# Earlier loading of the first gating group and later completion of the first norm's last tiles, at the boundary between the v projection and the gMLP group loop

A Trainium2 kernel in raw Bass, reviewed for correctness before it was run.

## The reference

~~~python
import jax, jax.numpy as jnp
from jax import lax
import numpy as np
D_MODEL = 1024
BATCH = 1
SEQ = 1024
DEPTH = 2
CHUNK = 64
N_MIXERS = 2
EPS = 1e-6
SGU_BLOCK = 128
GMLP_HIDDEN = 2 * D_MODEL
SGU_GROUPS = 8
SGU_GROUP_DIM = GMLP_HIDDEN // SGU_GROUPS
N_HEADS = 16
HEAD_DIM = D_MODEL // N_HEADS
LEFT_CHUNKS = 8
BAND = (LEFT_CHUNKS + 1) * CHUNK
REL_MIN = -(CHUNK - 1)
REL_MAX = 128
N_REL = REL_MAX - REL_MIN + 1
D_FF = -(-(8 * D_MODEL) // (3 * 256)) * 256
N_A = (DEPTH + 1) // 2
N_B = DEPTH // 2
kernel_name = "hybrid_gmlp_chunkattn_trunk"
def rms_norm(x, g):
    xf = x.astype(jnp.float32)
    y = xf * lax.rsqrt(jnp.mean(xf * xf, axis=-1, keepdims=True) + EPS)
    return (y * g.astype(jnp.float32)).astype(x.dtype)
def gmlp_mixer(h, w_in, v_gain, w_s, b_s, w_out):
    bsz, seq, _ = h.shape
    uv = jax.nn.gelu(h @ w_in)
    u, v = jnp.split(uv, 2, axis=-1)
    v = rms_norm(v, v_gain)
    nb = seq // SGU_BLOCK
    v = v.reshape(bsz, nb, SGU_BLOCK, SGU_GROUPS, SGU_GROUP_DIM)
    pos = jnp.arange(SGU_BLOCK)
    mask = (pos[None, :] // CHUNK) <= (pos[:, None] // CHUNK)
    w = w_s * mask.astype(w_s.dtype)[None]
    v = jnp.einsum('gpq,bnqgc->bnpgc', w, v) + b_s.T[None, None, :, :, None]
    y = u * v.reshape(bsz, seq, GMLP_HIDDEN)
    return y @ w_out
def chunk_attention(h, w_qkv, rel_bias, w_out):
    bsz, seq, _ = h.shape
    nc = seq // CHUNK
    qkv = (h @ w_qkv).reshape(bsz, seq, 3, N_HEADS, HEAD_DIM)
    q, k, v = qkv[:, :, 0], qkv[:, :, 1], qkv[:, :, 2]
    pad = LEFT_CHUNKS * CHUNK
    kp = jnp.pad(k, ((0, 0), (pad, 0), (0, 0), (0, 0)))
    vp = jnp.pad(v, ((0, 0), (pad, 0), (0, 0), (0, 0)))
    qi = jnp.arange(CHUNK)[:, None]
    kj = jnp.arange(BAND)[None, :]
    rel_idx = jnp.clip(qi - (kj - pad), REL_MIN, REL_MAX) - REL_MIN
    bias = rel_bias[:, rel_idx].astype(jnp.float32)
    scale = HEAD_DIM ** -0.5
    def one_chunk(c):
        start = c * CHUNK
        qc = lax.dynamic_slice_in_dim(q, start, CHUNK, axis=1)
        kc = lax.dynamic_slice_in_dim(kp, start, BAND, axis=1)
        vc = lax.dynamic_slice_in_dim(vp, start, BAND, axis=1)
        s = jnp.einsum('bqhd,bkhd->bhqk', qc, kc).astype(jnp.float32) * scale + bias
        valid = kj >= pad - start
        s = jnp.where(valid[None, None], s, -jnp.inf)
        p = jax.nn.softmax(s, axis=-1).astype(vc.dtype)
        return jnp.einsum('bhqk,bkhd->bqhd', p, vc)
    o = lax.map(one_chunk, jnp.arange(nc))
    o = jnp.moveaxis(o, 0, 1).reshape(bsz, seq, N_HEADS * HEAD_DIM)
    return o @ w_out
def swiglu(h, w_gate, w_up, w_down):
    return (jax.nn.silu(h @ w_gate) * (h @ w_up)) @ w_down
def setup_inputs(seed: int = 0) -> dict:
    key = jax.random.key(seed)
    ks = jax.random.split(key, 16)
    f32 = jnp.float32
    def nrm(k, shape, scale):
        return jax.random.normal(k, shape, f32) * scale
    return {
        "x": jax.random.normal(ks[0], (BATCH, SEQ, D_MODEL), f32),
        "norm_mix_g": 1.0 + nrm(ks[1], (DEPTH, D_MODEL), 0.05),
        "norm_ffn_g": 1.0 + nrm(ks[2], (DEPTH, D_MODEL), 0.05),
        "final_g": 1.0 + nrm(ks[3], (D_MODEL,), 0.05),
        "a_w_in": nrm(ks[4], (N_A, D_MODEL, 2 * GMLP_HIDDEN), D_MODEL ** -0.5),
        "a_v_gain": 1.0 + nrm(ks[5], (N_A, GMLP_HIDDEN), 0.05),
        "a_w_s": nrm(ks[6], (N_A, SGU_GROUPS, SGU_BLOCK, SGU_BLOCK), 0.5 * SGU_BLOCK ** -0.5),
        "a_b_s": 1.0 + nrm(ks[7], (N_A, SGU_GROUPS, SGU_BLOCK), 0.1),
        "a_w_out": nrm(ks[8], (N_A, GMLP_HIDDEN, D_MODEL), GMLP_HIDDEN ** -0.5),
        "b_w_qkv": nrm(ks[9], (N_B, D_MODEL, 3 * N_HEADS * HEAD_DIM), D_MODEL ** -0.5),
        "b_rel_bias": nrm(ks[10], (N_B, N_HEADS, N_REL), 0.5),
        "b_w_out": nrm(ks[11], (N_B, N_HEADS * HEAD_DIM, D_MODEL), (N_HEADS * HEAD_DIM) ** -0.5),
        "ffn_w_gate": nrm(ks[12], (DEPTH, D_MODEL, D_FF), D_MODEL ** -0.5),
        "ffn_w_up": nrm(ks[13], (DEPTH, D_MODEL, D_FF), D_MODEL ** -0.5),
        "ffn_w_down": nrm(ks[14], (DEPTH, D_FF, D_MODEL), D_FF ** -0.5),
    }
def reference(x, norm_mix_g, norm_ffn_g, final_g, a_w_in, a_v_gain, a_w_s, a_b_s,
              a_w_out, b_w_qkv, b_rel_bias, b_w_out, ffn_w_gate, ffn_w_up, ffn_w_down):
    for i in range(DEPTH):
        j = i // N_MIXERS
        hn = rms_norm(x, norm_mix_g[i])
        if i % N_MIXERS == 0:
            x = x + gmlp_mixer(hn, a_w_in[j], a_v_gain[j], a_w_s[j], a_b_s[j], a_w_out[j])
        else:
            x = x + chunk_attention(hn, b_w_qkv[j], b_rel_bias[j], b_w_out[j])
        hn = rms_norm(x, norm_ffn_g[i])
        x = x + swiglu(hn, ffn_w_gate[i], ffn_w_up[i], ffn_w_down[i])
    return rms_norm(x, final_g)
_drawn_inputs = setup_inputs
def setup_inputs(seed=0):
    import zlib
    import numpy as np
    out = dict(_drawn_inputs(seed))
    spreads = {}
    factors = {'a_v_gain': 4.039}
    for name, (base, spread) in spreads.items():
        noise = np.random.default_rng([zlib.crc32(name.encode()), seed]).standard_normal(out[name].shape)
        drawn = base * np.exp(spread * noise) if base else spread * noise
        out[name] = __import__('jax').numpy.asarray(drawn.astype(out[name].dtype))
    for name, factor in factors.items():
        out[name] = (out[name] * factor).astype(out[name].dtype)
    return out
~~~

## The kernel before

This version passed the check below.

Parts that the change does not touch are left out, as marked.

~~~python
from contextlib import ExitStack
import math
import concourse.bass as bass
from concourse import mybir
F32 = mybir.dt.float32
F32R = mybir.dt.float32r
ALU = mybir.AluOpType
ACT = mybir.ActivationFunctionType
P = 128
SEQ = 1024
D = 1024
KT = D // P
HALF = SEQ // 2
NH2 = SEQ // HALF
UNIT = 1024
CHUNK = 64
EPS = 1e-6
GMLP = 2 * D
GROUPS = 8
GDIM = GMLP // GROUPS
BLOCKS = SEQ // P
CB = GMLP // 512
HEADS = 16
HD = D // HEADS
PAIRS = HEADS // 2
LEFT = 8 * CHUNK // P
WIN = (LEFT + 1) * P
N_REL = 192
SHIFT = P
SPLIT = 512 - SHIFT
REV = WIN + P - 1
MASKED = -1e30
D_FF = 2816
CHUNKS = D_FF // (2 * P)
RAW = 2
KB = 1024
U_V = CB * 4
U_G = GROUPS * 4
U_B = PAIRS * 4
B_V, B_G = 0, U_V
B_B = B_G + U_G
UNITS = B_B + U_B
BLOCK = 512
F_BLOCKS = 8
MADE = {op: n + 1 for n, op in enumerate([
    "hi A11", "hi A12", "sum S1", "lo A11", "sum S3", "lo A12", "sum S2", "hi S3", "hi S2", "sum S4", "lo S2",
    "hi S1", "lo S3", "hi S4", "lo S1", "hi A22", "lo S4", "lo A22"])}
GROUP = len(MADE)
LAST = {op: GROUP + n + 1 for n, op in enumerate([
    "hi A11", "hi A12", "sum S1", "lo A11", "sum S3", "lo A12", "sum S2", "hi S3", "hi S2", "sum S4", "lo S2",
    "lo S3", "hi A22", "lo A22", "hi d0", "lo d0", "hi d1", "lo d1", "hi S1", "lo S1", "hi S4", "lo S4"])}
SLOT = {"A11": 0, "A12": 1, "S2": 2, "S3": 3, "S1": 4, "S4": 5, "A22": 6}
PROD = {op: n + 1 for n, op in enumerate(["A11", "A12", "S2", "S3", "S1", "A22", "S4"])}
PROD_LAST = {op: n + 1 for n, op in enumerate([(0, "A11"), (0, "A12"), (0, "S2"), (0, "S3"), (1, "A11"), (1, "A12"),
                                               (0, "A22"), (1, "S3"), (1, "S2"), (1, "A22"), (0, "S1"), (1, "S1"),
                                               (0, "S4"), (1, "S4")])}
ORDER = ["A11", "A12", "S2", "S3", "S1", "A22", "S4"]
MIDDLE = {op: n + 1 for n, op in enumerate(["sum S1", "lo A11", "sum S3", "lo A12", "sum S2", "sum S4", "lo S2", "lo S3",
                                            "lo S1", "lo A22", "lo S4"])}
MID = len(MIDDLE)
MID_MADE = 20 + GROUP
DOWN_RIGHT = {"A11": "B11", "A12": "B21", "S2": "T2", "S3": "T3", "S1": "T1", "A22": "T4", "S4": "B22"}
DOWN_TO = {"A11": (0, 0), "A12": (0, 0), "S2": (1, 0), "S3": (1, 1), "S1": (1, 1), "A22": (1, 0), "S4": (0, 1)}
HI_ORDER = ["B11", "B22", "B21", "T1", "T3", "T2", "T4"]
HI_LATE = ["B11", "B22", "T1", "T3", "T2", "B21", "T4"]
D_SUMS = 28
LATE = CHUNKS - 2
# ... lines 68 to 84 left out
N_PROD, N_SNAP, N_CADD = Count(12, 14), Count(4, 6), Count(4, 6)
MADE_SECOND, MADE_LAST = 20, middle(LATE, AT_D_LATE, MID, MID_MADE + MID)
# ... lines 87 to 95 left out
def trunk(nc, x_t, gains, v_gain, w_s_t, b_s, rel_rev, ident_d, w_units, f_blocks, f_down, out_t):
    v_scratch = nc.dram_tensor("v_scratch", [BLOCKS, P, GMLP], F32).ap()
    rel_scratch_t = nc.dram_tensor("rel_scratch", [HEADS, REV], F32)
    rel_scratch = rel_scratch_t.ap()
    with ExitStack() as ctx:
        def sb(name, at, shape, dt=F32):
            return nc.alloc_sbuf_tensor_at(name, shape, dt, offset=at)
        def sem(name):
            return ctx.enter_context(nc.semaphore(name))
        bank = [ctx.enter_context(nc.psum_tensor(f"bank{i}", [P, 512], F32)) for i in range(4)]
        scores = ctx.enter_context(nc.psum_tensor("scores", [P, 1024], F32))
        probs_t = ctx.enter_context(nc.psum_tensor("probs_t", [P, 1024], F32))
# ... lines 108 to 130 left out
        RIGHT = ["B11", "B21", "T2", "T3", "T1", "B22", "T4"]
# ... lines 132 to 140 left out
        F_AT = 35 * KB + 112 * KB
# ... lines 142 to 188 left out
        PT = 5 * KB
# ... lines 190 to 268 left out
        NORMS = ["load", "G", "F1", "B", "F2"]
# ... lines 270 to 299 left out
        N_FULL, N_HN = [0, 16, 48, 64], [16, 32, 60, 76]
        FFN_NORMS = (1, 3)
# ... lines 302 to 318 left out
        H_PART = {"B11": (0, 0), "B22": (1, 1), "T4": (0, 1), "B21": (1, 0)}
# ... lines 320 to 330 left out
        for pair in range(PAIRS):
# ... lines 332 to 338 left out
            else:
                order[pair] += out_events("out0", 0, KT) + [(("out1", n), 2 + n % 2) for n in range(KT)]
        plan = [(pair, event, b) for pair in order for event, b in order[pair]]
        number = {(pair, event): n for n, (pair, event, b) in enumerate(plan)}
        before = {(pair, event): max([m for m in range(n) if plan[m][2] == b], default=-1)
                  for n, (pair, event, b) in enumerate(plan)}
        bank_of = {(pair, event): bank[b] for pair, event, b in plan}
        P_BODY = len(order[1])
        def by_pair(table, it, event):
            if isinstance(it, int):
                return table[it, event]
            assert all(table[pair, event] == table[1, event] + (pair - 1) * P_BODY for pair in range(1, PAIRS - 1))
            return it * P_BODY + (table[1, event] - P_BODY)
        def p_number(it, what, i=0):
            return by_pair(number, it, (what, i))
# ... lines 354 to 360 left out
        NEXT_Q = [{4: (0,), 6: (1,), 8: (2,), 10: (3,), 12: (4,), 13: (5, 6), 14: (7,)}, {16: (0, 1), 17: (2,), 18: (3, 4), 19: (5,)}]
        LAG = 3
        STEPS = 16 + LAG + 1
# ... lines 364 to 381 left out
        @block.sync
        def _(sp):
            def unit(u, r, split):
                ge(sp, w_split, split)
                src = w_units[u] if isinstance(u, int) else w_units[bass.ds(u, 1), :, :].rearrange("u p n -> (u p) n")
                sp.dma_start(raw[r][:, :], src).then_inc(raw_in[r], 16)
            def load_x(h, ks):
                for k in ks:
                    sp.dma_start(x[:, k, toks(h)], x_t[k][:, toks(h)]).then_inc(x_in[h][k], 16)
            load_x(0, range(1))
            unit(0, 0, 0)
            sp.dma_start(gain[:, :, :], gains).then_inc(gain_in, 16)
            load_x(0, range(1, 4))
            unit(1, 1, 0)
            load_x(0, range(4, KT))
            sp.dma_start(ident[:, :], ident_d).then_inc(small_in, 16)
            sp.dma_start(vgain[:, :], v_gain).then_inc(small_in, 16)
            sp.dma_start(rel, rel_rev).then_inc(rel_in, 16)
            load_x(1, range(KT))
            for u in range(RAW, 3 * RAW):
                unit(u, u % RAW, 2 * u - 2 * RAW + 2)
            sp.wait_ge(rel_padded, 3)
            sp.dma_start(rel_scratch, rel_pad).then_inc(rel_out, 16)
            def units(lo, hi):
                with sp.Fori(lo // RAW, hi // RAW) as j:
                    for r in range(RAW):
                        unit(j * RAW + r, r, j * (2 * RAW) + (2 * r - 2 * RAW + 2))
            def ffn(i, units_before, d_free):
                s = hid[("F1", "F2")[i]]
                def block(it, n, b):
                    u = it * F_BLOCKS + (i * CHUNKS * F_BLOCKS + n)
                    src = f_blocks[u] if isinstance(u, int) else f_blocks[bass.ds(u, 1), :, :].rearrange("u p n -> (u p) n")
                    sp.dma_start(raw_block[b][:, :], src).then_inc(s.block_in[b], 16)
                def d_units(it):
                    u = it + i * CHUNKS
                    src = f_down[u] if isinstance(u, int) else f_down[bass.ds(u, 1), :, :, :].rearrange("u p f n -> (u p) f n")
                    sp.dma_start(d_raw[:, :, :], src).then_inc(s.d_in, 16)
                sp.wait_ge(w_split, 2 * units_before - 2)
# ... lines 420 to 457 left out
                def chunk(it):
                    gate_up(it, 0, lambda op: middle(it, AT_G0 - 1, MID, MID_MADE + MIDDLE[op]), order)
                    down_blocks(it - 1, lambda op: middle(it, AT_G0, MID, MID_MADE + MIDDLE[op]))
                    gate_up(it, 1, lambda op: middle(it, AT_D, MID, MID_MADE + MIDDLE[op]), order)
                gate_up(1, 1, lambda op: MADE_SECOND + MADE[op], first_order)
                with sp.Fori(2, LATE) as it:
                    chunk(it)
                chunk(LATE)
                down_blocks(LATE, lambda op: middle(LATE, AT_G1, MID, MID_MADE + MIDDLE[op]))
                gate_up(CHUNKS - 1, 0, lambda op: middle(LATE, AT_D_LATE, MID, MID_MADE + MIDDLE[op]), order)
                gate_up(CHUNKS - 1, 1, lambda op: MADE_LAST + MADE[op], first_order)
# ... lines 469 to 471 left out
            units(3 * RAW, B_B)
            ffn(0, B_B, lambda: sp.wait_ge(hid["G"].down, 16 * GROUPS))
            sp.wait_ge(hid["F1"].made, MADE_LAST + LAST["lo S4"])
            for r in range(RAW):
                unit(B_B + r, r, 0)
            units(B_B + RAW, UNITS)
            ffn(1, UNITS, lambda: sp.wait_ge(p_done, p_number(PAIRS - 1, "out1", 7) + 1))
            for k in range(KT):
                sp.wait_ge(y_pool, k + 1)
                sp.dma_start(out_t[k][:, toks(0)], x[:, k, toks(0)]).then_inc(y_out, 16)
            for k in range(KT):
                sp.wait_ge(y_full, k + 1)
                sp.dma_start(out_t[k][:, toks(1)], x[:, k, toks(1)]).then_inc(y_out, 16)
            sp.wait_ge(y_out, 16 * NH2 * KT)
        @block.gpsimd
        def _(pool):
# ... lines 488 to 509 left out
            def used_g(it, s):
                if isinstance(it, int) and s < 3:
                    pool.wait_ge(v_used, 3 * (CB - 1) + s + 1)
                elif isinstance(it, int):
                    pool.wait_ge(v_done, CB * BLOCKS)
                elif s < 2:
                    pool.wait_ge(hid["G"].mm, it * 4 + (s - 1))
# ... lines 517 to 690 left out
            ffn("F2")
            pool.wait_ge(sq_done, 8 * (NH2 * 4) + 8)
            for k in range(KT):
                pool.tensor_scalar(x[:, k, toks(0)], x[:, k, toks(0)], gain[:, 4, k:k + 1], None, ALU.mult
# ... lines 695 to 700 left out
        def _(pe):
# ... lines 702 to 712 left out
            def hn_block(t, k):
                rows = slice(t % 4 * P, (t % 4 + 1) * P)
                return hn_hi(t // 4, k)[:, rows], hn_lo(t // 4, k)[:, rows]
            def project(outs, slot, unit, h, norm, signal=None, hooks=(), each=False):
                pe.wait_ge(w_split, (unit + (len(outs) - 1)) * 2 + 2)
                for k in range(KT):
                    pe.wait_ge(hn_done, N_HN[norm] + tile_index(norm, h, k) + 1)
# ... lines 720 to 725 left out
            def mean(n, h):
                pe.wait_ge(acc_done, 7 * (NH2 * n + h) + 7)
                for t in range(HALF // P):
                    mm = pe.matmul(mean_bank(n, h)[:, t:t + 1], tmp[0][:, t * P:(t + 1) * P], ones[:, 0:1], start=True, stop=True)
                mm.then_inc(mean_done, 1)
            def spread(n, h):
                pe.wait_ge(diag_done, NH2 * n + h + 1)
                for t in range(HALF // P):
                    cols = slice(t * P, (t + 1) * P)
                    mm = pe.matmul(spread_bank(n, h)[:, cols], ones[:, :], rstd[h][:, cols], start=True, stop=True)
                mm.then_inc(rstd_done, 1)
            def v_block(it, first, last):
                for th in range(NH2):
                    for j in range(4):
# ... lines 740 to 754 left out
                        for kk in range(2):
                            k = 2 * j + kk
                            pe.wait_ge(hn_done, 8 * th + k + 1)
                            for t in range(4 * th, 4 * th + 4):
# ... lines 759 to 761 left out
                                product(bank[t][:, :], hn_block(t, k), w(j, kk * 512, kk * 512 + 512),
                                        k == 0, k == KT - 1, v_done if k == KT - 1 else v_used if end else None)
            def hidden(name, u0, per, it, last, norm, event, hi, lo, hooks):
                s = hid[name]
                def make(j):
# ... lines 767 to 776 left out
                def down(h, ahead=0):
                    pe.wait_ge(v_gelu, CB * BLOCKS)
                    if h == 0:
                        pe.wait_ge(w_split, (it * per + (u0 + per - 1)) * 2 + 2)
# ... lines 781 to 808 left out
            def gmlp_event(it, h, f, s, hooks):
                start = isinstance(it, int) and it == 0 and h == 0
                def u(f):
                    pe.wait_ge(v_gelu, (CB - 1) * BLOCKS + 2 * f + 2)
                    if not start:
                        pe.wait_ge(s.act, it * 4 + (2 * h + f))
# ... lines 815 to 817 left out
                elif f == 0:
                    u(0)
                    u(1)
                pe.wait_ge(v_gelu, CB * BLOCKS)
                pe.wait_ge(vs_lo, it * 8 + (4 * h + 4))
                pe.wait_ge(ws_lo_done, it + 1)
# ... lines 824 to 829 left out
            def ffn(name, norm):
# ... lines 831 to 835 left out
                def tiles(out, slot, right, start, stop, ks=range(4), waits=None):
                    for k in ks:
                        if waits is not None:
                            pe.wait_ge(hn_done, base + waits(k))
                        tile(out, slot, right, k, start and k == ks[0], stop and k == 3, s.prod if k == 3 else None)
# ... lines 841 to 1019 left out
            def fill(it, what, i=0):
                ge(pe, p_read, by_pair(before, it, (what, i)) + 1)
                return p_bank(it, what, i)
            def part(it, what, h, k, unit, slot):
                if k == 0:
                    fill(it, what, h)
                    pe.wait_ge(w_split, unit * 2 + 2)
                product(p_bank(it, what, h)[:, :], w(slot, k * P, (k + 1) * P), hn(h, k), k == 0, k == KT - 1,
                        p_done if k == KT - 1 else None)
# ... lines 1029 to 1075 left out
            def attention(it, first, last):
# ... lines 1077 to 1087 left out
                for m in range(STEPS):
# ... lines 1089 to 1108 left out
                    for n in (OUT0_LAST if last else OUT0).get(m, ()):
# ... lines 1110 to 1112 left out
                        out_product(it, "out0", n, 3 if last else 0)
                if not last:
                    for k in range(6, KT):
                        part(it, "q", 1, k, u + 3, 3)
                    return
                pe.wait_ge(o_lo_done, it * 2 + 2)
                for n in range(KT):
# ... lines 1120 to 1122 left out
                    if n == 3:
                        spread(3, 0)
            repeat(pe, CB, v_block)
            def gmlp(it, first, last):
                hidden("G", B_G, 4, it, last, 0, gmlp_event, y_hi, y_lo, {})
# ... lines 1128 to 1135 left out
        def _(act):
            def square(n, h, k):
                x_final(act, n, h, k)
                halves = NH2 * n + h
                if k == 0:
                    ge(act, mean_done, halves)
# ... lines 1142 to 1146 left out
            def std(n, h):
                act.wait_ge(mean_done, NH2 * n + h + 1)
                act.activation(std_col[:, :], mean_bank(n, h)[:, 0:HALF // P], ACT.Sqrt, bias=eps[:, 0:1], scale=1.0 / D
                               ).then_inc(std_done, 1)
            def copy_rstd(n, h):
                act.wait_ge(rstd_done, NH2 * n + h + 1)
                act.activation(rstd[h][:, :], spread_bank(n, h)[:, :], ACT.Copy).then_inc(rstd_copied, 1)
            def squares(n, h, lo=0):
                for k in range(lo, KT):
                    square(n, h, k)
            def hi_tiles(n, h, lo=0, hi=KT):
                for k in range(lo, hi if n < 4 else 0):
                    act.wait_ge(hn_full, N_FULL[n] + tile_index(n, h, k) + 1)
                    act.activation(part_hi(n, h, k), hn_full_at(n, h, k), ACT.Copy).then_inc(hn_hi_done, 1)
            def last_half(event_3):
                squares(1, 0)
                std(1, 0)
                event_3()
                hi_tiles(1, 0, 0, 6)
            vst = [atmp[0], atmp[1], full[0], full[1]]
            def v_block(it, first, last):
                for t in range(BLOCKS):
                    r = t % 4
                    if first and t == 4:
                        std(0, 1)
                        copy_rstd(0, 0)
                        copy_rstd(0, 1)
                    if first and t % 4 == 0:
                        act.wait_ge(inv_col, t // 4 + 1)
                    if last and t == 4:
                        hi_tiles(0, 0)
                    act.wait_ge(v_done, it * 8 + (t + 1))
                    ge(act, v_ssq, it * 8 + (t - 3))
                    if not (first and t < 4):
                        act.wait_ge(v_out[r], it * 32 + 16 * (t // 4))
                    act.activation(vst[r][:, :], bank[t][:, :], ACT.Gelu_apprx_tanh, scale=rstd_v[:, t:t + 1]).then_inc(v_gelu, 1)
                    act.wait_ge(v_gelu, it * 8 + (t + 1))
                    dst = v_scratch[t][:, it * 512:(it + 1) * 512] if isinstance(it, int) \
                        else v_scratch[t][:, bass.ds(it * 512, 512)]
                    act.dma_start(dst, vst[r][:, :]).then_inc(v_out[r], 16)
                if first:
                    hi_tiles(0, 1, 0, 4)
            def load_v(g, h):
                cols = slice(g * GDIM, (g + 1) * GDIM) if isinstance(g, int) else bass.ds(g * GDIM, GDIM)
                act.dma_start(v_raw[h][:, :, :], v_scratch[4 * h:4 * h + 4, :, cols].rearrange("t p n -> p t n")
                              ).then_inc(v_in[h], 16)
            def load_ws(g):
                if isinstance(g, int):
                    w_src, b_src = w_s_t[g], b_s[g:g + 1, :]
                else:
                    w_src = w_s_t[bass.ds(g, 1), :, :].rearrange("g q p -> (g q) p")
                    b_src = b_s[bass.ds(g, 1), :]
                act.dma_start(ws_raw[:, :], w_src).then_inc(ws_in, 16)
                act.dma_start(bs[:, :], b_src.broadcast_to([P, P])).then_inc(ws_in, 16)
            def hi_of_event(s, it, j, dst):
                act.wait_ge(s.full, it * 4 + (j + 1))
                h, f = divmod(j, 2)
                act.activation(dst[:, f, toks(h)], full[f][:, :], ACT.Copy).then_inc(s.hi, 1)
            def v_his(it, h):
                act.wait_ge(v_in[h], (it + 1) * 16)
                ge(act, hid["G"].mm, it * 4 + (2 * h - 2))
                for t in range(4):
                    act.activation(v_hi[h][:, t, :], v_raw[h][:, t, :], ACT.Copy,
                                   scale=rv[:, 4 * h + t:4 * h + t + 1]).then_inc(vs_hi, 1)
            def gmlp(it, first, last):
                s = hid["G"]
                if not last:
                    for h in range(NH2):
                        act.wait_ge(vs_lo, it * 8 + (4 * h + 4))
                        load_v(it + 1, h)
                act.wait_ge(ws_masked, it + 1)
                ge(act, s.mm, it * 4)
                act.activation(ws_hi, ws_raw[:, :], ACT.Copy).then_inc(ws_hi_done, 1)
                def event(j):
                    f = j % 2
                    act.wait_ge(u_done, it * 4 + (j + 1))
                    ge(act, s.full, it * 4 + (j - 1))
                    act.activation(atmp[f][:, :], u_bank(isinstance(it, int) and it == 0 and j < 2, f)[:, :], ACT.Gelu_apprx_tanh
                                   ).then_inc(s.act, 1)
                    hi_of_event(s, it, j, y_hi)
                    if f == 1 and not last:
                        v_his(it + 1, j // 2)
                for j in range(3):
                    event(j)
                if last:
                    last_half(lambda: event(3))
                    return
                event(3)
                act.wait_ge(ws_lo_done, it + 1)
                load_ws(it + 1)
            def ffn(name, n):
                w = hid[name]
                def snap(src, dst):
                    act.activation(dst[:, :], src[:, :], ACT.Copy).then_inc(w.snap, 1)
                def silu(src, dst):
                    act.activation(dst[:, :], src, ACT.Silu).then_inc(w.act, 1)
                def right_high(it, name):
                    part = {"B11": 1, "B22": 2, "B21": 4 if isinstance(it, int) and it == LATE else 3}.get(name)
                    if part:
                        act.wait_ge(w.full, it * 4 + part)
                    else:
                        act.wait_ge(w.t_full, it * 4 - 4 + {"T1": 1, "T3": 2, "T2": 3, "T4": 4}[name])
# ... lines 1249 to 1264 left out
                def first_chunk():
                    for i in range(4):
                        act.wait_ge(w.prod, i + 1)
                        act.activation(held[:, i, :], bank[i][:, :], ACT.Copy).then_inc(w.snap, 1)
                    hi_tiles(n, 0, 6, KT)
                    squares(n, 1)
                    act.wait_ge(w.prod, 5)
# ... lines 1272 to 1418 left out
            def attention(it, first, last):
# ... lines 1420 to 1438 left out
                if first:
                    load_bias(0)
                    query_hi(-1, 0)
                    key_hi(0)
                    hi_tiles(2, 1)
                    query_hi(0, 1, "q first")
                else:
                    key_hi(0)
                key_hi(1)
                for m in range(STEPS):
# ... lines 1449 to 1467 left out
                    if m in (1, 3):
                        p_hi_part(it, "vt", m // 2, v2_part(m // 2, False), by_head(p_bank(it, "vt", m // 2)))
                    if m == 16 and not last:
                        load_bias(it + 1)
                    if m in (8, 12, 16, 19):
                        o_move((m - 7) // 4)
                    if m in (12, 19):
                        act.wait_ge(o_added, it * 8 + (4 if m == 12 else 8))
                        if m == 19 or not first:
                            act.wait_ge(p_done, p_number(it, "out0" if m == 19 else "out1p", 7) + 1)
                        act.activation(flipped(o_hi[:, :]), tiled(o_full[:, :]), ACT.Copy).then_inc(o_hi_done, 1)
                    if m == 14 and not last:
                        query_hi(it, 0)
                    if m >= 13 and last:
                        square(3, 0, m - 13)
                if not last:
                    query_hi(it, 1)
                else:
                    squares(3, 0, 7)
                    std(3, 0)
                    hi_tiles(3, 0, 0, 6)
            act.wait_ge(consts, 1)
            act.wait_ge(gain_in, 16)
            for h in range(NH2):
                for k in range(KT):
                    act.wait_ge(x_in[h][k], 16)
                    act.activation(hn_hi(h, k), x[:, k, toks(h)], ACT.Copy, scale=gain[:, 0, k:k + 1]).then_inc(hn_hi_done, 1)
                    square(0, h, k)
                    if (h, k) == (1, 2):
                        std(0, 0)
            repeat(act, CB, v_block)
            act.wait_ge(v_sum, CB)
            act.activation(rv[:, :], ssq[:, :], ACT.Sqrt, bias=eps[:, 0:1], scale=1.0 / GMLP).then_inc(rv_std, 1)
            for r in range(4):
                act.wait_ge(v_out[r], 2 * CB * 16)
            act.wait_ge(rel_out, 16)
            for h in range(NH2):
                load_v(0, h)
            load_ws(0)
            hi_tiles(0, 1, 4)
            act.wait_ge(rv_done, 1)
            for h in range(NH2):
                v_his(0, h)
            repeat(act, GROUPS, gmlp)
            ffn("F1", 1)
            repeat(act, PAIRS, attention)
            ffn("F2", 3)
        @block.vector
        def _(dve):
            def add_squares(n, h, k):
                base = 7 * (NH2 * n + h)
                dve.wait_ge(sq_done, 8 * (NH2 * n + h) + k + 1)
                ge(dve, acc_done, base + k - 1)
                dve.tensor_tensor(tmp[0][:, :], tmp[0][:, :], square_buffer(k)[:, :], ALU.add).then_inc(acc_done, 1)
            def inverse(n, h):
                dve.wait_ge(std_done, NH2 * n + h + 1)
                col = rstd_col[:, :] if n else rstd_v[:, 4 * h:4 * h + 4]
                dve.reciprocal(col, std_col[:, :]).then_inc(inv_col, 1)
                dve.wait_ge(inv_col, NH2 * n + h + 1)
                dve.tensor_tensor(tiled(rstd[h][:, :]), ident[:, None, :].broadcast_to([P, HALF // P, P]),
                                  col[:, :, None].broadcast_to([P, HALF // P, P]), ALU.mult).then_inc(diag_done, 1)
            def rstd_in(n, h):
                if n == 0:
                    dve.wait_ge(rstd_copied, h + 1)
                    return rstd[h][:, :]
                dve.wait_ge(rstd_done, NH2 * n + h + 1)
                return norm_bank[:, :]
            def tile_full(n, h, k):
                dve.scalar_tensor_tensor(hn_full_at(n, h, k), x[:, k, toks(h)], gain[:, n, k:k + 1], rstd_in(n, h),
                                         ALU.mult, ALU.mult).then_inc(hn_full, 1)
            def tile_lo(n, h, k):
                dve.wait_ge(hn_hi_done, N_HN[n] + tile_index(n, h, k) + 1)
                dve.tensor_tensor(part_lo(n, h, k), hn_full_at(n, h, k), r32(part_hi(n, h, k)), ALU.subtract).then_inc(hn_done, 1)
            def tiles(n, h, ks=range(KT)):
                for k in ks:
                    tile_full(n, h, k)
                    if k > ks[0]:
                        tile_lo(n, h, k - 1)
                tile_lo(n, h, ks[-1])
            def sum_squares(n, h, add=lambda k: None):
                for k in range(KT + 1):
                    if k < KT:
# ... lines 1550 to 1552 left out
            def tile_ops(n, h):
                ops = [lambda: tile_full(n, h, 0)]
                for k in range(1, KT):
                    ops.append(lambda k=k: tile_full(n, h, k))
                    ops.append(lambda k=k: tile_lo(n, h, k - 1))
                return ops + [lambda: tile_lo(n, h, KT - 1)]
            def last_half(s, it, add, event_3):
                sum_squares(1, 0, lambda k: add(0, k))
                inverse(1, 0)
                event_3()
# ... lines 1563 to 1573 left out
            def v_block(it, first, last):
                for t in range(BLOCKS):
                    if first and t == 4:
                        inverse(0, 1)
                    if last and t == 4:
                        dve.wait_ge(v_done, it * 8 + 4)
                        tiles(0, 0, range(KT))
                    dve.wait_ge(v_gelu, it * 8 + (t + 1))
# ... lines 1582 to 1588 left out
                if first:
                    tiles(0, 1, range(4))
            def split_product(s, it, j, lo, hi_part, in1, up, between):
                h, f = divmod(j, 2)
                ge(dve, s.lo, it * 4 + (j - 1))
                dve.tensor_tensor(full[f][:, :], up, in1, ALU.mult).then_inc(s.full, 1)
                between()
                dve.wait_ge(s.hi, it * 4 + (j + 1))
                dve.tensor_tensor(lo[:, f, toks(h)], full[f][:, :], r32(hi_part[:, f, toks(h)]),
                                  ALU.subtract).then_inc(s.lo, 1)
            def adds(s, it, last):
                def add(h, n):
                    d = 8 * h + n
                    dve.wait_ge(s.down, it * 16 + (d + 1))
                    dve.tensor_tensor(x[:, n, toks(h)], bank[g_at(last, d)][:, :], x[:, n, toks(h)],
                                      ALU.add).then_inc(s.added, 1)
                return add
            def v_los(it, h, tiles):
                for t in tiles:
                    dve.wait_ge(vs_hi, it * 8 + (4 * h + t + 1))
                    dve.scalar_tensor_tensor(v_lo[h][:, t, :], v_raw[h][:, t, :], rv[:, 4 * h + t:4 * h + t + 1],
                                             r32(v_hi[h][:, t, :]), ALU.mult, ALU.subtract).then_inc(vs_lo, 1)
            def gmlp(it, first, last):
                s = hid["G"]
                dve.wait_ge(ws_in, (it + 1) * 32)
                dve.memset(ws_raw[CHUNK:P, 0:CHUNK], 0.0).then_inc(ws_masked, 1)
                dve.wait_ge(ws_hi_done, it + 1)
                dve.tensor_tensor(ws_lo, ws_raw[:, :], r32(ws_hi), ALU.subtract).then_inc(ws_lo_done, 1)
                def event(j, before=lambda: None, between=lambda: None):
                    f = j % 2
                    dve.wait_ge(s.mm, it * 4 + (j + 1))
                    ge(dve, s.full, it * 4 + j)
                    g_col = vgain[:, 2 * it + f:2 * it + f + 1] if isinstance(it, int) else vgain[:, bass.ds(it * 2 + f, 1)]
                    dve.scalar_tensor_tensor(tiled(mixed[:, :]), mix[f][:, :, 0:P], g_col,
                                             bs[:, None, :].broadcast_to([P, 4, P]), ALU.mult, ALU.add).then_inc(mix_done, 1)
                    dve.wait_ge(mix_done, it * 8 + (2 * j + 1))
                    dve.scalar_tensor_tensor(tiled(mixed[:, :]), mix[f][:, :, P:2 * P], g_col,
                                             tiled(mixed[:, :]), ALU.mult, ALU.add).then_inc(mix_done, 1)
                    dve.wait_ge(mix_done, it * 8 + (2 * j + 2))
                    before()
                    dve.wait_ge(s.act, it * 4 + (j + 1))
                    split_product(s, it, j, y_lo, y_hi, atmp[f][:, :], mixed[:, :], between)
                event(0)
                event(1)
                if not last:
                    v_los(it + 1, 0, range(4))
                event(2)
                if last:
                    last_half(s, it, adds(s, it, True), lambda: event(3))
                    return
                add = adds(s, it, False)
                def additions(lo, hi):
                    for k in range(lo, hi):
                        add(0, k)
                event(3, lambda: additions(0, 2), lambda: additions(2, 4))
                for h in range(NH2):
                    for k in range(KT):
                        if h or k > 3:
                            add(h, k)
                        if k % 4 == 3:
                            v_los(it + 1, 1, [2 * h + k // 4])
            def ffn(name, n):
                w = hid[name]
# ... lines 1652 to 1917 left out
            def attention(it, first, last):
# ... lines 1919 to 1954 left out
                for m in range(STEPS):
# ... lines 1956 to 1984 left out
                    if m == 2:
                        v_copy(1)
                    if m == 15 and not last:
                        query_lo(it, 0)
                    for n in OUT1P.get(m, ()) if not first else ():
                        out_add("out1p", 1, n)
                    if m in (8, 12, 16, 19):
# ... lines 1992 to 1996 left out
                    for n in (OUT0_LAST if last else ADD0).get(m, ()):
                        out_add("out0", 0, n)
                if not last:
                    mask_bias(it + 1)
                    query_lo(it, 1)
# ... lines 2002 to 2017 left out
            dve.wait_ge(gain_in, 16)
            for h in range(NH2):
                for k in range(KT):
                    dve.wait_ge(hn_hi_done, 8 * h + k + 1)
                    dve.scalar_tensor_tensor(hn_lo(h, k), x[:, k, toks(h)], gain[:, 0, k:k + 1], r32(hn_hi(h, k)),
                                             ALU.mult, ALU.subtract).then_inc(hn_done, 1)
                    if k:
                        add_squares(0, h, k)
                    if (h, k) == (1, 4):
                        dve.wait_ge(small_in, 32)
                        inverse(0, 0)
            dve.wait_ge(rel_in, 16)
            lead = WIN - P - 1
            dve.tensor_copy(rel_pad[:, 0:lead], rel[:, 0:1].broadcast_to([HEADS, lead])).then_inc(rel_padded, 1)
            dve.tensor_copy(rel_pad[:, lead:lead + N_REL], rel).then_inc(rel_padded, 1)
            dve.tensor_copy(rel_pad[:, lead + N_REL:], rel[:, N_REL - 1:N_REL].broadcast_to([HEADS, REV - lead - N_REL])
                            ).then_inc(rel_padded, 1)
            repeat(dve, CB, v_block)
            dve.wait_ge(v_done, CB * BLOCKS)
            tile_full(0, 1, 4)
            tile_full(0, 1, 5)
            dve.wait_ge(rv_std, 1)
            dve.reciprocal(rv[:, :], rv[:, :]).then_inc(rv_done, 1)
            tile_lo(0, 1, 4)
            tile_full(0, 1, 6)
            tile_lo(0, 1, 5)
            tile_full(0, 1, 7)
            tile_lo(0, 1, 6)
            tile_lo(0, 1, 7)
            dve.wait_ge(rv_done, 1)
            for h in range(NH2):
                v_los(0, h, range(4))
            repeat(dve, GROUPS, gmlp)
            ffn("F1", 1)
            repeat(dve, PAIRS, attention)
            ffn("F2", 3)
def kernel(x, norm_mix_g, norm_ffn_g, final_g, a_w_in, a_v_gain, a_w_s, a_b_s, a_w_out, b_w_qkv, b_rel_bias,
           b_w_out, ffn_w_gate, ffn_w_up, ffn_w_down):
    import numpy as np
    import concourse.bacc as bacc
    from concourse.bass_utils import run_bass_kernel_spmd
    def tile_of(w, n):
        return w[:, n * P:(n + 1) * P].reshape(KT, P, P).transpose(1, 0, 2).reshape(P, UNIT)
    def rows_of(w, n):
        return w[n * P:(n + 1) * P, :]
    a = [np.asarray(t) for t in (a_w_in, a_w_out, b_w_qkv, b_w_out, ffn_w_gate, ffn_w_up, ffn_w_down)]
    w_in, w_out, w_qkv, w_o = (t[0] for t in a[:4])
    gate, up, down = a[4:]
    units = np.empty((UNITS, P, UNIT), np.float32)
    at = 0
    def put(unit):
        nonlocal at
        units[at] = unit
        at += 1
    for cb in range(CB):
        for j in range(4):
            v = w_in[2 * j * P:(2 * j + 2) * P, GMLP + cb * 512:GMLP + (cb + 1) * 512]
# ... lines 2075 to 2114 left out
    ins = [nc.dram_tensor(name + "_in", t.shape, F32, kind="ExternalInput").ap() for name, t in arrays.items()]
    out = nc.dram_tensor("out_t", (KT, P, SEQ), F32, kind="ExternalOutput").ap()
# ... lines 2117 to 2120 left out
~~~

## The change

The change shortens the stall between the v projection and the first gMLP group. Weight units 2 and 3 are interleaved with the loads of the second half of x. The group 0 loads of v, the spatial weights and the bias are issued in the middle of the last v block, where the scratch columns they need are already stored. The last four normalised tiles of half 1 and the second half of group 0's v split move into the first group, behind the first GELU, so that TensorE can start on half 0 sooner.

~~~diff
--- before.py
+++ after.py
@@ -396,10 +396,13 @@
             load_x(0, range(4, KT))
             sp.dma_start(ident[:, :], ident_d).then_inc(small_in, 16)
             sp.dma_start(vgain[:, :], v_gain).then_inc(small_in, 16)
             sp.dma_start(rel, rel_rev).then_inc(rel_in, 16)
-            load_x(1, range(KT))
-            for u in range(RAW, 3 * RAW):
+            unit(RAW, 0, 2)
+            load_x(1, range(4))
+            unit(RAW + 1, 1, 4)
+            load_x(1, range(4, KT))
+            for u in range(2 * RAW, 3 * RAW):
                 unit(u, u % RAW, 2 * u - 2 * RAW + 2)
             sp.wait_ge(rel_padded, 3)
             sp.dma_start(rel_scratch, rel_pad).then_inc(rel_out, 16)
             def units(lo, hi):
@@ -1173,8 +1176,14 @@
                         copy_rstd(0, 1)
                     if first and t % 4 == 0:
                         act.wait_ge(inv_col, t // 4 + 1)
                     if last and t == 4:
+                        for store in v_out:
+                            act.wait_ge(store, 2 * 16)
+                        act.wait_ge(rel_out, 16)
+                        for h in range(NH2):
+                            load_v(0, h)
+                        load_ws(0)
                         hi_tiles(0, 0)
                     act.wait_ge(v_done, it * 8 + (t + 1))
                     ge(act, v_ssq, it * 8 + (t - 3))
                     if not (first and t < 4):
@@ -1209,26 +1218,39 @@
                     act.activation(v_hi[h][:, t, :], v_raw[h][:, t, :], ACT.Copy,
                                    scale=rv[:, 4 * h + t:4 * h + t + 1]).then_inc(vs_hi, 1)
             def gmlp(it, first, last):
                 s = hid["G"]
-                if not last:
+                def load_next():
                     for h in range(NH2):
                         act.wait_ge(vs_lo, it * 8 + (4 * h + 4))
                         load_v(it + 1, h)
+                if not first and not last:
+                    load_next()
                 act.wait_ge(ws_masked, it + 1)
                 ge(act, s.mm, it * 4)
                 act.activation(ws_hi, ws_raw[:, :], ACT.Copy).then_inc(ws_hi_done, 1)
-                def event(j):
+                def gelu(j):
                     f = j % 2
                     act.wait_ge(u_done, it * 4 + (j + 1))
                     ge(act, s.full, it * 4 + (j - 1))
                     act.activation(atmp[f][:, :], u_bank(isinstance(it, int) and it == 0 and j < 2, f)[:, :], ACT.Gelu_apprx_tanh
                                    ).then_inc(s.act, 1)
+                def event(j, between=lambda: None):
+                    gelu(j)
+                    between()
                     hi_of_event(s, it, j, y_hi)
-                    if f == 1 and not last:
+                    if j % 2 == 1 and not last:
                         v_his(it + 1, j // 2)
-                for j in range(3):
-                    event(j)
+                def rest_of_norm():
+                    hi_tiles(0, 1, 4)
+                    v_his(0, 1)
+                event(0, rest_of_norm if first else lambda: None)
+                if first:
+                    for store in v_out:
+                        act.wait_ge(store, 2 * CB * 16)
+                    load_next()
+                event(1)
+                event(2)
                 if last:
                     last_half(lambda: event(3))
                     return
                 event(3)
@@ -1497,18 +1519,10 @@
                         std(0, 0)
             repeat(act, CB, v_block)
             act.wait_ge(v_sum, CB)
             act.activation(rv[:, :], ssq[:, :], ACT.Sqrt, bias=eps[:, 0:1], scale=1.0 / GMLP).then_inc(rv_std, 1)
-            for r in range(4):
-                act.wait_ge(v_out[r], 2 * CB * 16)
-            act.wait_ge(rel_out, 16)
-            for h in range(NH2):
-                load_v(0, h)
-            load_ws(0)
-            hi_tiles(0, 1, 4)
             act.wait_ge(rv_done, 1)
-            for h in range(NH2):
-                v_his(0, h)
+            v_his(0, 0)
             repeat(act, GROUPS, gmlp)
             ffn("F1", 1)
             repeat(act, PAIRS, attention)
             ffn("F2", 3)
@@ -1613,8 +1627,12 @@
                 dve.wait_ge(ws_in, (it + 1) * 32)
                 dve.memset(ws_raw[CHUNK:P, 0:CHUNK], 0.0).then_inc(ws_masked, 1)
                 dve.wait_ge(ws_hi_done, it + 1)
                 dve.tensor_tensor(ws_lo, ws_raw[:, :], r32(ws_hi), ALU.subtract).then_inc(ws_lo_done, 1)
+                if first:
+                    dve.wait_ge(v_done, CB * BLOCKS)
+                    tiles(0, 1, range(4, KT))
+                    v_los(0, 1, range(4))
                 def event(j, before=lambda: None, between=lambda: None):
                     f = j % 2
                     dve.wait_ge(s.mm, it * 4 + (j + 1))
                     ge(dve, s.full, it * 4 + j)
@@ -2032,22 +2050,12 @@
             dve.tensor_copy(rel_pad[:, lead:lead + N_REL], rel).then_inc(rel_padded, 1)
             dve.tensor_copy(rel_pad[:, lead + N_REL:], rel[:, N_REL - 1:N_REL].broadcast_to([HEADS, REV - lead - N_REL])
                             ).then_inc(rel_padded, 1)
             repeat(dve, CB, v_block)
-            dve.wait_ge(v_done, CB * BLOCKS)
-            tile_full(0, 1, 4)
-            tile_full(0, 1, 5)
             dve.wait_ge(rv_std, 1)
             dve.reciprocal(rv[:, :], rv[:, :]).then_inc(rv_done, 1)
-            tile_lo(0, 1, 4)
-            tile_full(0, 1, 6)
-            tile_lo(0, 1, 5)
-            tile_full(0, 1, 7)
-            tile_lo(0, 1, 6)
-            tile_lo(0, 1, 7)
             dve.wait_ge(rv_done, 1)
-            for h in range(NH2):
-                v_los(0, h, range(4))
+            v_los(0, 0, range(4))
             repeat(dve, GROUPS, gmlp)
             ffn("F1", 1)
             repeat(dve, PAIRS, attention)
             ffn("F2", 3)
~~~

## The check

The check is the build for the chip, then a run in the instruction-level simulator with its race detector on. The run must end, and the outputs must be finite and agree with the reference within bounds. The ways it can end:

A. it passes
B. a data race: two accesses to the same memory (SBUF, PSUM or DRAM) that nothing orders, a PSUM bank conflict among them
C. a semaphore race: a wait that different increments can meet, or an increment or clear that is not ordered with a wait and can change what the wait sees
D. deadlock or hang: instructions wait on each other for ever, whether the build finds the cycle, the simulator stops, or the run times out
E. NaN or inf turns up in an output or on the way
F. wrong values: finite, but they differ from the reference by more than the check allows
G. a read of memory that was never written or still holds another tile's data, or an access out of bounds
H. the build refuses the kernel: no space, an operand or instruction that the hardware rules do not allow, or a check of the builder such as low-precision accumulation
I. the chip stops the program with an error

## The review, before the run

**Sync queue.** `unit(RAW, 0, 2)` and `unit(RAW + 1, 1, 4)` keep the thresholds of the old formula `2 * u - 2 * RAW + 2` (2 and 4). Units 4 and 5 keep 6 and 8. Each x tile has its own semaphore, so its place in the queue does not matter. Splits of units 0 and 1 should not need half 1 of x. Safe.

**Early group 0 loads.** Group 0 reads columns 0–255, which block 0 stored. Each `v_out[r]` gets 32 per trip, and `act.wait_ge(v_out[r], it * 32 + 16 * (t // 4))` keeps one store per semaphore in flight. At trip 3, t = 4, each has already been waited to 96, so `act.wait_ge(store, 2 * 16)` covers the data. `rel_out` is still awaited. Whether `v_raw`, `ws_raw` or `bs` shares SBUF with something live in the last v block cannot be seen in this excerpt.

**Order and deadlock in the first group.**
- DVE does ws_lo, then `tiles(0, 1, range(4, KT))`, whose `tile_lo` waits on ACT's `hi_tiles(0, 1, 4)`.
- ACT reaches that after `gelu(0)`, which needs `u_done` 1. PE gives it from half 0 tiles, made in the last v block.
- `v_his(0, 1)` raises `vs_hi` to 8, and `v_los(0, 1)` raises `vs_lo` to 8. Both come before DVE's event 0, so `load_next`'s waits for 4 and 8 are met.
- The counters `hn_full`, `hn_hi_done`, `hn_done`, `vs_hi` and `vs_lo` keep the same order of increments. No cycle found.

**Overwriting of hn half 1, k ≥ 4.** `dve.wait_ge(v_done, CB * BLOCKS)` still precedes it. Safe.

**v_raw reuse.** `load_next` waits for `vs_lo`. Safe. `ws_raw` and `bs` reuse is unchanged.

**The staging buffers of the v stores: the doubtful place.** `vst = [atmp[0], atmp[1], full[0], full[1]]` are the sources of `act.dma_start(dst, vst[r][:, :]).then_inc(v_out[r], 16)`. The last stores, trip 3 and t = 4..7, bring each `v_out[r]` from 112 to 128. Inside the v blocks the highest wait is 3·32 + 16 = 112, so nothing there covers these four stores.

The old code waited for 128 on all four (`act.wait_ge(v_out[r], 2 * CB * 16)`) before any gMLP work. That wait also protected the reuse of `atmp` and `full`. The new code puts it after `event(0, ...)`. Two writes in event 0 now precede it:
- ACT's `gelu(0)` writes `atmp[0]`. It waits on `u_done` ≥ 1, and `ge(act, s.full, -1)` asks nothing. The t = 4 store may still be reading `atmp[0]`.
- DVE's `split_product` writes `full[0]`, the source of the t = 6 store. It waits on `s.mm`, `mix_done` and `s.act`, none of which follows a `v_out` wait for 128.

No other path helps. `v_sum` and `v_ssq` order only DVE's reads of the staging tiles. `v_in` belongs to loads issued before these stores. PE's visible waits on `v_gelu` count the GELU and not the store. Issue from ACT's own queue gives no completion order; the Trainium skill's page "DMA: Bandwidth & Descriptors" makes the completion semaphore the ordering a kernel has.

Event 1 (`atmp[1]`, `full[1]`) is safe because the wait precedes it on ACT and DVE follows through `s.act` ≥ 2. In time the stores have probably drained by then, so the values would likely be right. The ordering is still missing, and a race detector looks for exactly that.

**Numerics.** The arithmetic is unchanged.

Least trust: the `v_out` wait placed after `event(0, ...)` in ACT's `gmlp`.

A 12%, B 77%, C 3%, D 3%, E 1%, F 2%, G 1%, H 1%, I 0%.

Forecast: B

## The result

The version failed with a data race.

~~~text
RaceCondition: Single-core race (core 0)
WRITE(atmp0_142) without proper synchronization with prior op READ(atmp0_142) that updates v_out0 to 128, but this WRITE only waited on v_out0 >= 112. The prior op is SDMA packets on HWDGE queue of Activation (qActDynamicHW) engines 0,1,2,3,4,5,6,7,8,9,10,11,12,13,14,15 (#32 on engine 0).
Prior Instruction I-9594 : ACT DMACopy wait:S[v_gelu]>=29 out=[dt.float32@v_scratch_set+1050112:[[2048, 128], [1, 512]]] in=[dt.float32@atmp0_142_set:[[512, 128], [1, 512]]] queue=qActDynamicHW mode=Copy oob_is_err=True cce_op=AluOpType.bypass single_packet=False ant_dge_precooked=True  update:S[v_out0]+=16
Current Instruction I-9624 : ACT Activation wait:S[u_done]>=1 out=[dt.float32@atmp0_142_set:[[512, 128], [1, 512]]] in=[dt.float32@bank1_set:[[512, 128], [1, 512]], 0, 1, 0] func=ActivationFunctionType.Gelu_apprx_tanh  update:S[g_act]++1
~~~

## The repair

A later version passed the same check. Against the failing version:

~~~diff
--- before.py
+++ after.py
@@ -1237,22 +1237,23 @@
                 def event(j, between=lambda: None):
                     gelu(j)
                     between()
                     hi_of_event(s, it, j, y_hi)
                     if j % 2 == 1 and not last:
                         v_his(it + 1, j // 2)
                 def rest_of_norm():
                     hi_tiles(0, 1, 4)
                     v_his(0, 1)
-                event(0, rest_of_norm if first else lambda: None)
                 if first:
                     for store in v_out:
                         act.wait_ge(store, 2 * CB * 16)
+                event(0, rest_of_norm if first else lambda: None)
+                if first:
                     load_next()
                 event(1)
                 event(2)
                 if last:
                     last_half(lambda: event(3))
                     return
                 event(3)
                 act.wait_ge(ws_lo_done, it + 1)
                 load_ws(it + 1)
~~~

## Which parts matter

Each of these was run through the same check:

- only the part of the repair at lines 1246 to 1246 (from `event(0, rest_of_norm if first else lambda: None)`) of the failing version: deadlocked ("DeadlockException: Deadlock detected! / simulate(): machine quiescent with 17 timeline(s) still parked — deadlock: /   core 0 I-11795: parked on SemWait { wait: SyncWait { sync_type: semaphore, id: 137, ant_name: Some("hn_hi_done"), wait_mode: sem_ge_imm, wait_value: Some(29), wait_reg: None }, receive_overhead_ns: 7 }")
- only the part of the repair at lines 1250 to 1250 (from `load_next()`) of the failing version: failed with a data race, as before

## Why

**The fault.** In the v blocks, ACT stages each GELU result in `vst = [atmp[0], atmp[1], full[0], full[1]]`. It then stores that buffer with `act.dma_start(dst, vst[r][:, :]).then_inc(v_out[r], 16)`. With CB = 4 trips and two stores per trip, `v_out[0]` gets eight increments of 16 and ends at 128.

**The arithmetic.** The prior instruction waits on `v_gelu` ≥ 29. That is `it * 8 + (t + 1)` with it = 3 and t = 4, so it is the last store out of `atmp[0]`. Its output offset agrees: `v_scratch[4]` starts at 4·128·2048 = 1048576, and column 3·512 = 1536 brings that to 1050112. Just before it, `act.wait_ge(v_out[r], it * 32 + 16 * (t // 4))` asked for 3·32 + 16 = 112. That covers the seven earlier stores, and the eighth brings the semaphore to 128.

In the failing version nothing waits for 128 before group 0's `event(0, ...)`. Its `gelu(0)` writes `atmp[0]` after `act.wait_ge(u_done, it * 4 + (j + 1))`, which is `u_done` ≥ 1. The `ge(act, s.full, ...)` beside it has the threshold −1. The wait for `2 * CB * 16` stands only after `event(0, ...)`. The tool reports this pair: a write that "only waited on v_out0 >= 112" against a read that takes `v_out0` to 128.

The version before the change waited for 128 on all four semaphores ahead of `repeat(act, GROUPS, gmlp)`. That wait ordered the loads from `v_scratch`, and it also released the four staging buffers. Moving it behind `event(0, ...)` still orders the later loads, but not the first reuse of `atmp[0]` and `full[0]`.

By the code, `full[0]` has the same gap. DVE's `split_product` writes it in event 0, and it is the source of the t = 6 store. The tool stopped at the first pair, so no run reports this one.

**The repair.** It puts the four waits for `2 * CB * 16` ahead of `event(0, ...)`. The value 128 can be met only when all eight stores on a semaphore have completed, so `gelu(0)` can no longer overwrite a buffer that is being read. DVE's write of `full[0]` follows through `s.act` ≥ 1, which `gelu(0)` now raises after the waits. This is a real ordering and a cure.

**The parts.** The repair is one move, and neither half works alone.

- Only the deletion at line 1246 takes `event(0, ...)` out, and `rest_of_norm` with it. `hn_hi_done` then has 16 + 4 + 8 = 28 increments, and `hi_tiles(0, 1, 4)`, which makes the 29th, is never issued. In DVE's order in group 0, `tile_lo(0, 1, 4)` comes before `v_los(0, 1, range(4))`. It waits for 29, the value in the message. In ACT's order `load_next()` is now reached without `v_his(0, 1)`. By the code it waits for `vs_lo` ≥ 8, which DVE raises only in that later `v_los`. The message does not name the engine; the printed wait that fits is DVE's in `tile_lo`.
- Only the insertion at line 1250 leaves the early `event(0, ...)` in place and adds a second one, so it fails with a data race as before.

The second `if first:` keeps `load_next()` after `event(0, ...)` and confines it there to the first group. It must stay there, because its wait for `vs_lo` ≥ 8 depends on `v_his(0, 1)` inside that event. Moving both ahead of the event should deadlock (not run).

**Not settled.** It is not shown whether waiting for 128 only on `v_out[0]` and `v_out[2]` before `event(0, ...)`, with the other two after it, would pass (not run). The early group 0 loads, the reordered weight units and the late norm tiles are left as they were by the repair, and the later version passed.

## On a chip

It could do harm: a store still reading `atmp[0]` would put part of u's GELU into columns 1536 to 2047 of `v_scratch[4]`, which groups 6 and 7 read later, with wrong finite values as the outcome. The code shows that the order is missing, and the Trainium skill's page "DMA: Bandwidth & Descriptors" says that only the full completion count shows a transfer has landed. No run shows whether the store would in practice still be in flight when the GELU starts.

## The review in hindsight

The review was right and named the very pair the tool reported: the t = 4 store of trip 3 out of `atmp[0]` against ACT's `gelu(0)`, with 112 waited and 128 needed.

The deciding step was to treat the moved wait as guarding two things. The review listed the staging buffers from `vst = [atmp[0], atmp[1], full[0], full[1]]`. It then computed the highest wait inside the v blocks as 3·32 + 16 = 112, and asked which write to those buffers now comes before `act.wait_ge(store, 2 * CB * 16)`. It also closed the tempting excuse that the store and the GELU are both issued by ACT.

Its second pair, `full[0]` against the t = 6 store, follows from the code, but no run reports it separately. Its finding of no cycle in the first group agrees with the repaired version, which keeps that order of work and passes. No real flaw stands out.

## What to carry to other kernels

When a wait on a store's completion is moved later, list everything it guarded, including the readers of the destination and the next writer of the source buffer. For each staging buffer, compare the highest semaphore value waited for before its reuse with the value the last store reaches. Issue from the same engine does not order a later compute write behind a transfer that is still reading; look for a wait for the full completion count on the path to that write. If the wait must move back, check the neighbouring work for its own dependencies, because here `load_next()` needs work done inside `event(0, ...)`, and the run with that event dropped ended in a deadlock.
